# A change to a kernel

A Trainium2 kernel in Tile. Each change is traced through the code before it is run; then its result is given, and at the end why.

## The inputs

From the reference program:

~~~python
D_MODEL = 2048
BATCH = 1
SEQ = 256
DEPTH = 1
GRID_W = 64
CTX_LEN = 256
HEAD_DIM = 128
N_Q_HEADS = 16
N_KV_HEADS = 4
Q_PER_KV = N_Q_HEADS // N_KV_HEADS
WINDOW = 128
BLOCK = 128
ROPE_THETA = 10000.0
GLA_HEADS = 4
GLA_DK = D_MODEL // 2 // GLA_HEADS
GLA_DV = D_MODEL // GLA_HEADS
GLA_LOWRANK = 16
GLA_GATE_NORM = 16.0
GLA_CHUNK = 64
D_FF = 5632
CONV_W = 3
EPS = 1e-6
ATTN_WIDTH = N_Q_HEADS * HEAD_DIM
KV_WIDTH = N_KV_HEADS * HEAD_DIM
GLA_K_WIDTH = GLA_HEADS * GLA_DK
GLA_V_WIDTH = GLA_HEADS * GLA_DV
IN_SPLITS = (ATTN_WIDTH, KV_WIDTH, KV_WIDTH, GLA_K_WIDTH, GLA_K_WIDTH, GLA_V_WIDTH, GLA_V_WIDTH,
             GLA_LOWRANK, GLA_LOWRANK, D_MODEL, D_MODEL)
IN_WIDTH = sum(IN_SPLITS)
kernel_name = "hybrid_swa_gla_convffn_prefix_dit"
_drawn_inputs = setup_inputs
def setup_inputs(seed: int = 0) -> dict:
    key = jax.random.key(seed)
    ks = jax.random.split(key, 24)
    D, L = D_MODEL, DEPTH
    def nrm(k, shape, s):
        return jax.random.normal(k, shape, jnp.float32) * s
    return {
        "x": nrm(ks[0], (BATCH, SEQ, D), 1.0),
        "c": nrm(ks[1], (BATCH, D), 1.0),
        "ctx": nrm(ks[2], (BATCH, CTX_LEN, D), 1.0),
        "c_ctx": nrm(ks[3], (D,), 1.0),
        "w_mod": nrm(ks[4], (L, D, 6 * D), 0.5 * D ** -0.5),
        "b_mod": nrm(ks[5], (L, 6 * D), 0.02),
        "g_mix": 1.0 + nrm(ks[6], (L, D), 0.05),
        "w_in": nrm(ks[7], (L, D, IN_WIDTH), D ** -0.5),
        "q_norm": 1.0 + nrm(ks[8], (L, HEAD_DIM), 0.05),
        "k_norm": 1.0 + nrm(ks[9], (L, HEAD_DIM), 0.05),
        "attn_sink": nrm(ks[10], (L, N_Q_HEADS), 0.5),
        "w_gate_f": nrm(ks[11], (L, GLA_LOWRANK, GLA_K_WIDTH), GLA_LOWRANK ** -0.5),
        "b_gate_f": nrm(ks[12], (L, GLA_K_WIDTH), 0.1),
        "w_gate_b": nrm(ks[13], (L, GLA_LOWRANK, GLA_K_WIDTH), GLA_LOWRANK ** -0.5),
        "b_gate_b": nrm(ks[14], (L, GLA_K_WIDTH), 0.1),
        "gla_norm": 1.0 + nrm(ks[15], (L, GLA_DV), 0.05),
        "w_attn_o": nrm(ks[16], (L, ATTN_WIDTH, D), ATTN_WIDTH ** -0.5),
        "w_gla_o": nrm(ks[17], (L, GLA_V_WIDTH, D), GLA_V_WIDTH ** -0.5),
        "w_out": nrm(ks[18], (L, D, D), D ** -0.5),
        "g_ffn": 1.0 + nrm(ks[19], (L, D), 0.05),
        "w_up": nrm(ks[20], (L, D, 2 * D_FF), D ** -0.5),
        "conv_w": nrm(ks[21], (L, CONV_W, 2 * D_FF), CONV_W ** -0.5),
        "conv_b": nrm(ks[22], (L, 2 * D_FF), 0.02),
        "w_down": nrm(ks[23], (L, D_FF, D), D_FF ** -0.5),
    }
def setup_inputs(seed=0):
    import zlib
    import numpy as np
    out = dict(_drawn_inputs(seed))
    spreads = {}
    factors = {'b_mod': 2.771,
     'g_mix': 4.929,
     'q_norm': 8.0,
     'k_norm': 8.0,
     'attn_sink': 8.0,
     'w_gate_f': 3.885,
     'b_gate_f': 8.0,
     'w_gate_b': 4.315,
     'b_gate_b': 8.0,
     'gla_norm': 8.0,
     'g_ffn': 3.663,
     'conv_b': 8.0}
    for name, (base, spread) in spreads.items():
        noise = np.random.default_rng([zlib.crc32(name.encode()), seed]).standard_normal(out[name].shape)
        drawn = base * np.exp(spread * noise) if base else spread * noise
        out[name] = __import__('jax').numpy.asarray(drawn.astype(out[name].dtype))
    for name, factor in factors.items():
        out[name] = (out[name] * factor).astype(out[name].dtype)
    return out
~~~

## The kernel

This version passes the check below. Parts that the changes do not touch are left out, as marked.

~~~python
from contextlib import ExitStack
import numpy as np
import concourse.bass as bass
import concourse.tile as tile
from concourse import mybir
F32 = mybir.dt.float32
F32R = mybir.dt.float32r
U8 = mybir.dt.uint8
AF = mybir.ActivationFunctionType
ALU = mybir.AluOpType
AX = mybir.AxisListType
PSUM = bass.MemoryType.PSUM
P = 128
D = 2048
T = 256
KT = D // P
HD = 128
GRID_W = 64
EPS = 1e-6
NEG = -3.0e38
QA, KA, VA, QB, KB, VB, RB = 0, 2048, 2560, 3072, 4096, 5120, 7168
LR, GA, GB = 9216, 9248, 11296
NCOL = 128 + 4 * 88 + 16
MODB = [(0, 1), (1, 1)] + [(t, 2) for t in range(2, 16, 2)]
DFF = 5632
SCALE = HD ** -0.5
def layer_kernel(ctx, tc, A, out):
    nc = tc.nc
    V, S, G, PE = nc.vector, nc.scalar, nc.gpsimd, nc.tensor
    pool = lambda *a, **k: ctx.enter_context(tc.tile_pool(*a, **k))
    cst = pool(name="cst", bufs=1)
    big = pool(name="big", bufs=16)
    wr = pool(name="wr", bufs=7)
    wh = pool(name="wh", bufs=3)
    f2 = pool(name="f2", bufs=1)
    sm = pool(name="sm", bufs=4)
    dram = pool(name="dram", bufs=1, space=bass.MemoryType.DRAM)
    acc = pool(name="acc", bufs=4, space=PSUM)
    ps = pool(name="ps", bufs=1, space=PSUM)
    w_in = A["w_in"][0]
    w_mod = A["w_mod"][0]
    F2_BUFS = {"fa": 4, "fb": 4, "fc": 6, "mod": 2}
    def M(name, shape, dt=F32):
        return big.tile(shape, dt, name=name, tag="M")
    def W2(tag, name, shape, dt=F32):
        return f2.tile(shape, dt, name=name, tag=tag, bufs=F2_BUFS[tag])
    def bank(name, shape=(P, 512), side=False):
        return ps.tile(list(shape), F32, name=name, tag="side" if side else "main", bufs=3 if side else 1)
    def split(hi, lo, src):
        S.activation(hi, src, AF.Copy)
        V.tensor_tensor(lo, src, hi.bitcast(F32), op=ALU.subtract)
    last, pin = [None], [None]
    def mm(*a, **k):
        last[0] = PE.matmul(*a, **k).ins
    def after(i):
        if pin[0] is not None:
            tc.add_manual_dep(i.ins, pin[0].name, mybir.DependencyInfo(
                mybir.DependencyClass.NoSync, mybir.DependencyReason.DATA), reason="place among the products")
        return i
    def mm_b(*a, **k):
        return after(PE.matmul(*a, **k))
    def turn_b(*a):
        return after(PE.transpose(*a))
    chain = [None]
    def load(dst, src):
        d = nc.sync.dma_start(dst, src).ins
        if chain and chain[-1] is None:
            chain[:] = [d]
        elif chain:
            tc.add_manual_dep(d, chain[-1].name, mybir.DependencyInfo(
                mybir.DependencyClass.NoSync, mybir.DependencyReason.DATA), reason="order of loads")
            chain[:] = [d]
        return d
    cT = sm.tile([P, KT, 2], F32, name="cT", tag="t128", bufs=2)
    nc.scalar.dma_start(cT, A["k_cT"])
    sel = cst.tile([P, 34], F32, name="sel")
    nc.scalar.dma_start(sel, A["k_sel"])
    cols = cst.tile([P, NCOL], F32, name="cols")
    nc.scalar.dma_start(cols, A["k_cols"])
    ident = cst.tile([P, P], F32, name="ident")
    G.dma_start(ident, A["k_ident"])
    ones = cst.tile([P, P], F32, name="ones")
    V.memset(ones, 1.0)
    cS = W2("fb", "cS", [P, KT, 32])
    V.memset(cS, 0.0)
    ccol = cst.tile([P, KT], F32, name="ccol")
    silu_c = S.activation(cS[:, :, 0:2], cT, AF.Silu)
    with tc.issue_after(silu_c.ins):
        S.preload_act_table_set("natural_log_exp_and_others")
    V.tensor_copy(ccol, cS[:, :, 0])
    bmod, gmix, gffn = cols[:, 0:96], cols[:, 96:112], cols[:, 112:128]
    cw0, cw1, cw2, cb = (cols[:, 128 + 88 * i:216 + 88 * i] for i in range(4))
    nbg = cols[:, 480:496]
    bsc1 = cst.tile([P, KT], F32, name="bsc1")
    V.tensor_scalar(bsc1, bmod[:, 16:32], 1.0, None, op0=ALU.add)
    bg_steps = []
    bg_rate = [0.0, 0.0]
    beside = []
    later = []
    def defer(n, fn):
        later.append([n, fn])
    def flush():
        while later:
            later.pop(0)[1]()
    def tick():
        pin[0] = last[0]
        for e in later:
            e[0] -= 1
        due = [e for e in later if e[0] < 0]
        later[:] = [e for e in later if e[0] >= 0]
        for e in due:
            e[1]()
        if beside:
            beside[2] += beside[1]
            while beside[2] >= 1.0:
                beside[2] -= 1.0
                next(beside[0], None)
        bg_rate[1] += bg_rate[0]
        while bg_rate[1] >= 1.0 and bg_steps:
            bg_rate[1] -= 1.0
            bg_steps.pop(0)()
        pin[0] = None
    def wload(src):
        n = src.shape[0] // P
        raw = wr.tile([P, 2, 512], F32, name="raw", tag="raw")
        load(raw[:, 0:n, :], src.rearrange("(c p) d -> p c d", p=P))
        return raw
    def wsplit(src):
        raw = wload(src)
        with tc.high_priority():
            hi = wh.tile([P, 2, 512], F32R, name="whi", tag="whi")
            lo = wh.tile([P, 2, 512], F32R, name="wlo", tag="wlo")
            n = src.shape[0] // P
            split(hi[:, 0:n, :], lo[:, 0:n, :], raw[:, 0:n, :])
        return hi, lo
    def proj_nat(w, r0, c0, kts, lhs, evac, get=wsplit):
        banks = [acc.tile([P, 512], F32, name="acc", tag="acc") for _ in lhs]
        for k0 in kts[::2]:
            tick()
            nk = min(2, kts[-1] + 1 - k0)
            hi, lo = get(w[r0 + k0 * P:r0 + (k0 + nk) * P, c0:c0 + 512])
            for i, l in enumerate(lhs):
                for k in range(nk):
                    kt = k0 + k
                    ahi, alo = l(kt)
                    mm(banks[i], ahi, hi[:, k, :], start=(kt == kts[0]), stop=False)
                    mm(banks[i], alo, hi[:, k, :], start=False, stop=False)
            for i, l in enumerate(lhs):
                for k in range(nk):
                    kt = k0 + k
                    mm(banks[i], l(kt)[0], lo[:, k, :], start=False, stop=(kt == kts[-1]))
        for i in range(len(lhs)):
            evac(i, banks[i])
    def proj_T(w, c0, kts, rhs, evac, get=wsplit):
        n = len(rhs)
        per = 2 // n
        banks = [acc.tile([P, 512], F32, name="acc", tag="acc") for _ in range(4 // per)]
        for k0 in kts[::2]:
            tick()
            nk = min(2, kts[-1] + 1 - k0)
            hi, lo = get(w[k0 * P:(k0 + nk) * P, c0:c0 + 512])
            for part in range(2):
                for f in range(4):
                    for k in range(nk):
                        kt = k0 + k
                        w_ = (lo if part else hi)[:, k, f * P:(f + 1) * P]
                        for i, r in enumerate(rhs):
                            b = (f % per) if n == 1 else i
                            o = banks[f // per][:, b * T:(b + 1) * T]
                            ahi, alo = r(kt)
                            mm(o, w_, ahi, start=(kt == kts[0] and b == 0 and part == 0),
                                      stop=(kt == kts[-1] and part == 1), skip_group_check=True)
                            if part == 0:
                                mm(o, w_, alo, start=False, stop=False, skip_group_check=True)
        for i in range(len(banks)):
            evac(i, banks[i])
    def proj_pair(w, c0, kts, pair, banks, evac):
        for k0 in kts[::2]:
            tick()
            nk = min(2, kts[-1] + 1 - k0)
            hi, lo = wsplit(w[k0 * P:(k0 + nk) * P, c0:c0 + 512])
            for f in range(4):
                for k in range(nk):
                    mm(banks[f], hi[:, k, f * P:(f + 1) * P], pair(k0 + k),
                              start=(k0 + k == kts[0]), stop=False, skip_group_check=True)
            for f in range(4):
                for k in range(nk):
                    mm(banks[f][:, 0:T], lo[:, k, f * P:(f + 1) * P], pair(k0 + k)[:, 0, :],
                              start=False, stop=(k0 + k == kts[-1]), skip_group_check=True)
        for f in range(4):
            evac(f, banks[f])
    ALL = list(range(KT))
    def mod_both(b):
        t0, n = MODB[b]
        w = 2 * n * P
        nk = 2048 // w
        src = A[f"k_wm{b}"]
        raws, a = [], []
        def get(i):
            raw = M("mraw", [P, nk, w])
            load(raw, src[i].rearrange("p (k w) -> p k w", k=nk))
            raws.append(raw)
        def step(i):
            if i == 0:
                a.append(bank(f"pm{b}", (P, w), side=True))
            for k in range(nk):
                kt = i * nk + k
                q = 32 * (kt % 4)
                PE.matmul(a[0][q:q + 32, :], cS[:, kt, :], raws[i][:, k, :], start=(kt < 4), stop=(kt >= 12))
            if i == 16 // nk - 1:
                tr = W2("fb", "mtr", [P, w])
                V.tensor_copy(tr, a[0])
                pc = bank(f"pcol{b}", (P, 2, n, 2))
                for part in range(2):
                    for j in range(n):
                        PE.matmul(pc[:, part, j, :], tr[:, (part * n + j) * P:(part * n + j + 1) * P], sel[:, 0:2],
                                  start=True, stop=True)
                for part, dst, add in ((0, shift1, bmod), (1, scale1, bsc1)):
                    d = dst[:, :, t0:t0 + n]
                    V.tensor_tensor(d, pc[:, part].rearrange("p n s -> p s n"),
                                    add[:, t0:t0 + n].unsqueeze(1).to_broadcast([P, 2, n]), op=ALU.add)
                d = scale1[:, :, t0:t0 + n]
                V.tensor_tensor(d, d, gmix[:, t0:t0 + n].unsqueeze(1).to_broadcast([P, 2, n]), op=ALU.mult)
        n_ = 16 // nk
        return [lambda i=i: get(i) for i in range(n_)], [lambda i=i: step(i) for i in range(n_)]
    def mod_latent(parts, put=lambda fn: defer(3, fn)):
        seq = [(part, dst, j, k0) for part, dst in parts for j in range(4) for k0 in range(0, KT, 2)]
        raws, a = {}, []
        def get(i):
            if i < len(seq) and i not in raws:
                part, _, j, k0 = seq[i]
                c0 = part * D + j * 512
                raws[i] = wload(w_mod[k0 * P:k0 * P + 256, c0:c0 + 512])
        def step(i):
            part, dst, j, k0 = seq[i]
            get(i)
            get(i + 1)
            if k0 == 0:
                a[:] = [W2("mod", "macc", [P, 512])]
            raw = raws[i]
            for k in range(2):
                kt = k0 + k
                if kt == 0:
                    V.tensor_scalar(a[0], raw[:, 0, :], ccol[:, 0:1], None, op0=ALU.mult)
                else:
                    V.scalar_tensor_tensor(a[0], raw[:, k, :], ccol[:, kt:kt + 1], a[0],
                                           op0=ALU.mult, op1=ALU.add)
            if k0 == KT - 2:
                tr = W2("mod", "mtr", [P, 16, 32])
                V.transpose(tr.rearrange("p a c -> p (a c)"), a[0])
                rs = sm.tile([P, 16], F32, name="mrs", tag="mrs", bufs=2)
                V.tensor_reduce(rs, tr, op=ALU.add, axis=AX.X)
                def out():
                    pc = bank("pcl", (32, 16))
                    mm_b(pc, sel[:, 0:32], rs, start=True, stop=True)
                    pv = pc.rearrange("p (a b) -> p b a", b=4)
                    d = dst[:, 4 * j:4 * j + 4]
                    for b4 in range(4):
                        V.tensor_copy(d[32 * b4:32 * b4 + 32, :], pv[:, b4, :])
                    b0 = part * 16 + j * 4
                    V.tensor_tensor(d, d, bmod[:, b0:b0 + 4], op=ALU.add)
                put(out)
        return [lambda i=i: step(i) for i in range(len(seq))]
    def rows_from_cols(name, col):
        pt = bank("pt_" + name, (KT, P), side=True)
        turn_b(pt, col, ident)
        row = sm.tile([KT, P], F32, name="row", tag="t128", bufs=2)
        S.activation(row, pt, AF.Copy)
        d = dram.tile([KT, P], F32, name="d" + name)
        G.dma_start(d, row)
        r = M(name, [P, D])
        G.dma_start(r, d.rearrange("k p -> (k p)").partition_broadcast(P))
        return r
    shift1 = cst.tile([P, 2, KT], F32, name="shift1")
    scale1 = cst.tile([P, 2, KT], F32, name="scale1")
    shift2 = cst.tile([P, KT], F32, name="shift2")
    scale2 = cst.tile([P, KT], F32, name="scale2")
    gcol1 = cst.tile([P, KT], F32, name="gcol1")
    gcol2 = cst.tile([P, KT], F32, name="gcol2")
    def rms_scale(ss, n, shape):
        v = sm.tile(shape, F32, name="msq", tag="msq")
        r = sm.tile(shape, F32, name="rstd", tag="rstd")
        t = sm.tile(shape, F32, name="newt", tag="newt")
        V.tensor_scalar(v, ss, 1.0 / n, EPS, op0=ALU.mult, op1=ALU.add)
        S.activation(r, v, AF.Ln)
        S.activation(r, r, AF.Exp, scale=-0.5)
        V.tensor_tensor(t, r, r, op=ALU.mult)
        V.tensor_tensor(t, t, v, op=ALU.mult)
        V.tensor_scalar(t, t, -0.5, 1.5, op0=ALU.mult, op1=ALU.add)
        V.tensor_tensor(r, r, t, op=ALU.mult)
        return r
    def token_rows(tag, name, cols):
        pr = bank("pr", (P, T), side=True)
        for t in range(2):
            dg = sm.tile([P, P], F32, name="dg", tag="t128", bufs=2)
            V.tensor_scalar(dg, ident, cols[:, t:t + 1], None, op0=ALU.mult)
            PE.matmul(pr[:, t * P:(t + 1) * P], ones[:, 0:P], dg, start=True, stop=True)
        r = W2(tag, name, [P, T])
        S.activation(r, pr, AF.Copy)
        return r
    groups = [(0, 1), (1, 1), (2, 2), (4, 4), (8, 4), (12, 4)]
    xr, rrow1 = [], []
    def load_tokens(s):
        ps_ = bank("pss", (P, T), side=True)
        src = A["k_cxT" if s else "k_xT"]
        for h in range(2):
            x_ = M(f"xr{s}{h}", [P, 8, T])
            load(x_, src[h])
            xr.append(x_)
            sq = M("sq", [P, 8, T])
            for g in range(2):
                k4 = slice(4 * g, 4 * g + 4)
                if g:
                    V.tensor_tensor(sq[:, k4, :], x_[:, k4, :], x_[:, k4, :], op=ALU.mult)
                else:
                    S.activation(sq[:, k4, :], x_[:, k4, :], AF.Square)
                for k in range(4 * g, 4 * g + 4):
                    PE.matmul(ps_, ones[:, 0:P], sq[:, k, :], start=(h == 0 and k == 0), stop=(h == 1 and k == 7))
        vt = W2("fb", "vt", [P, 2, T])
        v, t = vt[:, 0, :], vt[:, 1, :]
        r = W2("fa", f"rrow{s}", [P, T])
        V.tensor_scalar(v, ps_, 1.0 / D, EPS, op0=ALU.mult, op1=ALU.add)
        S.activation(r, v, AF.Ln)
        S.activation(r, r, AF.Exp, scale=-0.5)
        V.tensor_tensor(t, r, r, op=ALU.mult)
        V.tensor_tensor(t, t, v, op=ALU.mult)
        V.tensor_scalar(t, t, -0.5, 1.5, op0=ALU.mult, op1=ALU.add)
        V.tensor_tensor(r, r, t, op=ALU.mult)
        rrow1.append(r)
    def h_tok(s, t):
        return lambda kt: (hh[s][kt // 8][:, kt % 8, t * P:(t + 1) * P],
                           hl[s][kt // 8][:, kt % 8, t * P:(t + 1) * P])
    def h_all(s):
        return lambda kt: (hh[s][kt // 8][:, kt % 8, :], hl[s][kt // 8][:, kt % 8, :])
    h_x = [h_tok(0, 0), h_tok(0, 1)]
    h_xc = h_x + [h_tok(1, 0), h_tok(1, 1)]
    def affine_split(hi, lo, xk, row, scale, shift):
        V.scalar_tensor_tensor(xk, xk, scale, row, op0=ALU.mult, op1=ALU.mult)
        S.activation(hi, xk, AF.Identity, bias=shift)
        V.scalar_tensor_tensor(lo, xk, shift, hi.bitcast(F32), op0=ALU.add, op1=ALU.subtract)
    def affine_group(s, t0, n):
        for kt in range(t0, t0 + n):
            if kt % 8 == 0:
                hh[s].append(M(f"h{s}{kt // 8}hi", [P, 8, T], F32R))
                hl[s].append(M(f"h{s}{kt // 8}lo", [P, 8, T], F32R))
            xk = xr[2 * s + kt // 8][:, kt % 8, :]
            affine_split(hh[s][kt // 8][:, kt % 8, :], hl[s][kt // 8][:, kt % 8, :], xk, rrow1[s],
                         scale1[:, s, kt:kt + 1], shift1[:, s, kt:kt + 1])
    def add_to(dst, first):
        def evac(i, b):
            if first:
                S.activation(dst(i), b, AF.Copy)
            else:
                V.tensor_tensor(dst(i), dst(i), b, op=ALU.add)
        return evac
    hh, hl = [[], []], [[], []]
    mods = [mod_both(b) for b in range(len(MODB))]
    of_group = [[b for b, (t, _) in enumerate(MODB) if t0 <= t < t0 + n] for t0, n in groups]
    def mods_of(g):
        return [f for b in of_group[g] for gs in zip(*mods[b]) for f in gs]
    for gi, (t0, n) in enumerate(groups):
        kts = ALL[t0:t0 + n]
        if gi == 0:
            load_tokens(0)
            for f in mods_of(0):
                f()
        while bg_steps:
            bg_steps.pop(0)()
        if gi + 1 < len(groups):
            bg_steps.extend(mods_of(gi + 1))
            ticks = 6 if gi == 0 else 4 * ((n + 1) // 2)
            bg_rate[:] = [1.3 * len(bg_steps) / ticks + 0.01, 0.0]
        affine_group(0, t0, n)
        if gi == 0:
            qb0 = [W2("fc", "qb0", [P, 512]) for _ in range(4)]
        for j in range(2):
            proj_T(w_in, QB + j * 512, kts, [h_all(0)], add_to(lambda i, j=j: qb0[2 * j + i], gi == 0))
        if gi == 0:
            kbt = M("kb0", [P, 4, 512])
            vb0 = M("vb0", [P, 4, 512])
            kept = {}
            def once(key):
                def get(src):
                    if key not in kept:
                        kept[key] = wsplit(src)
                    return kept[key]
                return get
            for s in range(2):
                if s:
                    load_tokens(1)
                    affine_group(1, t0, n)
                def k_evac(i, b, s=s):
                    S.activation(kbt[:, 2 * i:2 * i + 2, s * T:(s + 1) * T], b.rearrange("p (f t) -> p f t", f=2),
                                 AF.Copy)
                proj_T(w_in, KB, kts, [h_all(s)], k_evac, once("k"))
                proj_nat(w_in, 0, VB, kts, h_xc[2 * s:2 * s + 2],
                         add_to(lambda i, s=s: vb0[:, 2 * s + i, :], True), once("v"))
        else:
            affine_group(1, t0, n)
            proj_T(w_in, KB, kts, [h_all(0), h_all(1)], add_to(lambda i: kbt[:, i, :], False))
            proj_nat(w_in, 0, VB, kts, h_xc, add_to(lambda i: vb0[:, i, :], False))
    chain.clear()
    V.tensor_scalar(nbg, nbg, -1.0, None, op0=ALU.mult)
    lmask = cst.tile([P, 7, P], U8, name="lmask")
    lm = M("lm", [P, 7, P])
    G.dma_start(lm, A["k_lmask"])
    V.tensor_copy(lmask, lm)
    wtm = M("wtm", [P, 1024])
    for j in range(4):
        G.dma_start(wtm[32 * j:32 * j + 16, :], A["w_gate_f"][0])
        G.dma_start(wtm[32 * j + 16:32 * j + 32, :], A["w_gate_b"][0])
    wgl = M("wgl", [P, 2048], F32R)
    wg = wgl[:, 0:1024]
    lr = wgl[:, 1024:2048].rearrange("p (d t) -> p d t", d=2)
    S.activation(wg, wtm, AF.Copy)
    V.tensor_tensor(wg[64:P, :], wtm[64:P, :], wg[64:P, :].bitcast(F32), op=ALU.subtract)
    wlr = W2("fb", "wlr", [P, KT, 32])
    G.dma_start(wlr, A["k_wlr"])
    pl = bank("plr")
    for k4 in range(4):
        for s in range(2):
            for part in (hh, hl):
                for k in range(4):
                    kt = 4 * k4 + k
                    PE.matmul(pl[32 * k:32 * k + 32, s * T:(s + 1) * T], wlr[:, kt, :],
                              part[s][kt // 8][:, kt % 8, :].bitcast(F32),
                              start=(k4 == 0 and s == 0 and part is hh),
                              stop=(k4 == 3 and part is hl), skip_group_check=True)
    lrp = W2("fb", "lrp", [P, 512])
    S.activation(lrp, pl, AF.Copy)
    pl = bank("plr2")
    for j in range(4):
        PE.matmul(pl[32 * j:32 * j + 32, :], sel[:, 0:32], lrp, start=True, stop=True)
    for d in range(2):
        mk = sel[:, 32 + d:33 + d]
# ... lines 436 to 440 left out
    ssg = sm.tile([P, 4, 2], F32, name="ssg", bufs=1)
    og = []
    def q_evac(half):
        def eq(i, b):
            S.activation(qbt[:, half * 4 + 2 * i:half * 4 + 2 * i + 2, :],
                         b.rearrange("p (f t) -> p f t", f=2), AF.Copy, scale=1.0 / 16)
        return eq
    def gla_A(h, kb, qb, res):
# ... lines 449 to 451 left out
        R = M("segs", [P, 4, 2, T])
        PF, SB, SX, PX = (R[:, i] for i in range(4))
        G.memset(R[:, 2:4], 0.0)
        gc = []
        for d in range(2):
            g_ = W2("fc", "gc", [P, 2, T])
            for dt in range(2):
                f = 2 * h + dt
                pz = bank("pz", side=True)
                mm_b(pz, wg[:, f * P:(f + 1) * P], lr[:, d, :], start=True, stop=True)
                b = nbg[:, d * 8 + f:d * 8 + f + 1]
                e = W2("fb", "ge", [P, 512])
# ... lines 464 to 466 left out
                S.activation(e, e, AF.Exp, scale=-1.0)
                S.activation(e, e, AF.Ln, bias=ones[:, 0:1])
                V.tensor_tensor((PF if d == 0 else SB)[:, dt, :], mn[:, 0:T], e[:, 0:T], op=ALU.add)
                G.tensor_tensor(g_[:, dt, :], mn[:, T:2 * T], e[:, T:2 * T], op=ALU.add)
            gc.append(g_)
            yield
        at = sm.tile([P, 2, P], F32, name="at", tag="at", bufs=1)
        pa = bank("pa", (P, 2, P), side=True)
        for t in range(2):
            for dt in range(2):
                mm_b(pa[:, t, :], k_[:, dt, t * P:(t + 1) * P], q_[:, dt, t * P:(t + 1) * P],
                          start=(dt == 0), stop=(dt == 1))
        V.tensor_scalar(at, pa, 2.0, None, op0=ALU.mult)
        def halves(x, m):
            v = x.rearrange("p d (n two h) -> p (d n) two h", two=2, h=m)
            return v[:, :, 0, :], v[:, :, 1, :]
        def products(lv, q2, k2):
            pa = bank("pa", (P, 2, P), side=True)
            for t in range(2):
                tq = t if lv < 7 else 1 - t
                for dt in range(2):
                    mm_b(pa[:, t, :], k2[:, dt, t * P:(t + 1) * P],
                              q2[:, dt, tq * P:(tq + 1) * P], start=(dt == 0), stop=(dt == 1))
            if lv < 7:
                V.copy_predicated(at, lmask[:, lv:lv + 1, :].to_broadcast([P, 2, P]), pa)
            else:
                split(ats[0][:, 0], ats[0][:, 1], at)
                split(ats[1][:, 0], ats[1][:, 1], pa)
        ats = [W2("fc", "ats", [P, 2, 2, P], F32R) for _ in range(2)]
        for lv in range(8):
            m = 1 << lv
# ... lines 498 to 525 left out
        q3 = W2("fa", "q3", [P, 2, T])
        for dst, e in ((q2, PF), (q3, SB)):
            S.activation(dst, e, AF.Exp, scale=-1.0 / 16)
            V.tensor_tensor(dst, dst, q_, op=ALU.mult)
        kf = W2("fa", "kf", [P, 2, T])
        kg = W2("fa", "kg", [P, 2, T])
        tot = sm.tile([P, 2], F32, name="tot", tag="tot", bufs=2)
        one = ones[:, 0:1].to_broadcast([P, T])
        for dt in range(2):
            V.tensor_tensor_scan(kf[:, dt, :], one, gc[0][:, dt, :], 0.0, op0=ALU.mult, op1=ALU.add)
            V.memset(kg[:, dt, 0:1], 0.0)
            V.tensor_tensor_scan(kg[:, dt, 1:T], ones[:, 0:1].to_broadcast([P, T - 1]), gc[1][:, dt, 0:T - 1], 0.0,
                                 op0=ALU.mult, op1=ALU.add)
        V.tensor_scalar(tot, kf[:, :, T - 1], -1.0 / 16, None, op0=ALU.mult)
        for dt in range(2):
            S.activation(kf[:, dt, :], kf[:, dt, :], AF.Exp, scale=1.0 / 16, bias=tot[:, dt:dt + 1])
        S.activation(kg, kg, AF.Exp, scale=-1.0 / 16)
        V.tensor_tensor(kf, kf, kc, op=ALU.mult)
        V.tensor_tensor(kg, kg, kc, op=ALU.mult)
        yield
        yield
        pa = bank("pa", (P, 2, T), side=True)
        for t in range(2):
            for i, (kk, qq) in enumerate(((kf, q2), (kg, q3))):
                for dt in range(2):
                    mm_b(pa[:, t, :], kk[:, dt, t * P:(t + 1) * P], qq[:, dt, :],
                              start=(i == 0 and dt == 0), stop=(i == 1 and dt == 1))
        atc = [W2("fc", "atc", [P, 2, T], F32R) for _ in range(2)]
        split(atc[0], atc[1], pa)
        res.extend((ats, atc))
    def gla_o(h, a, vh, vl):
        ats, atc = a
        if h % 2 == 0:
            og.append(M(f"og{h}", [P, 2, 2, 512]))
        for t in range(2):
            po = bank("po", side=True)
            n = 0
            for s in range(4):
                if s < 2:
                    i = 0 if s == t else 1
                    ah, al = ats[i][:, 0, s, :], ats[i][:, 1, s, :]
                else:
                    ah = atc[0][:, s - 2, t * P:(t + 1) * P]
                    al = atc[1][:, s - 2, t * P:(t + 1) * P]
                for x_, y_ in ((ah, vh), (ah, vl), (al, vh)):
                    mm_b(po, x_, y_[:, s, :], start=(n == 0), stop=(n == 11))
                    n += 1
            S.activation(og[h // 2][:, h % 2, t, :], po, AF.Copy)
            junk = W2("fb", "junk", [P, 512])
            S.activation(junk, po, AF.Square, accum_out=ssg[:, h, t:t + 1])
    def v_block(c0, name):
        vh, vl = M(name + "h", [P, 4, 512], F32R), M(name + "l", [P, 4, 512], F32R)
        proj_nat(w_in, 0, c0, ALL, h_xc, lambda i, b: split(vh[:, i, :], vl[:, i, :], b))
        return vh, vl
    bg_steps.extend(mod_latent(((3, shift2), (4, scale2), (2, gcol1))))
    bg_rate[:] = [0.3, 0.0]
    qbt = M("qb", [P, 8, T])
    for i in range(4):
        q_evac(i // 2)(i % 2, qb0[i])
    def with_gla(h, kb, block):
        res = []
        beside[:] = [gla_A(h, kb, qbt, res), 1.65, 0.0]
        v = block()
        for _ in beside[0]:
            pass
        beside.clear()
        return res, v
    def kb_block():
        kb = M("kb1", [P, 4, 512])
        proj_T(w_in, KB + 512, ALL, [h_all(0), h_all(1)], lambda i, b: S.activation(kb[:, i, :], b, AF.Copy))
        return kb
    a, kb1 = with_gla(0, kbt, kb_block)
    v = M("v0h", [P, 4, 512], F32R), M("v0l", [P, 4, 512], F32R)
    for i in range(4):
        split(v[0][:, i, :], v[1][:, i, :], vb0[:, i, :])
    gla_o(0, a, *v)
    for h in (1, 2, 3):
        a, v = with_gla(h, kb1 if h > 1 else kbt, lambda h=h: v_block(VB + h * 512, f"v{h}"))
        gla_o(h, a, *v)
    att = M("att", [P, 2048])
# ... lines 606 to 608 left out
    G.dma_start(amask, A["k_amask"])
    rope = W2("fc", "rope", [P, 2, 2, P])
    G.dma_start(rope, A["k_rope"])
    norms = W2("fb", "norms", [P, 2, P])
    G.dma_start(norms[:, 0, :], A["q_norm"][0].partition_broadcast(P))
    G.dma_start(norms[:, 1, :], A["k_norm"][0].partition_broadcast(P))
    sink = cst.tile([P, 16], F32, name="sink")
# ... lines 616 to 622 left out
    def norm_rope(b, r, t, tag):
        y = W2(tag, "y", [P, 4, P])
        S.activation(y, b.rearrange("p (h d) -> p h d", h=4), AF.Copy)
        sq = W2("fc", "sq", [P, 512])
        S.activation(sq, y.rearrange("p h d -> p (h d)"), AF.Square)
        s4 = sm.tile([P, 4], F32, name="s4", tag="s4")
        V.tensor_reduce(s4, sq.rearrange("p (h d) -> p h d", h=4), op=ALU.add, axis=AX.X)
        r4 = rms_scale(s4, HD, [P, 4])
        V.tensor_tensor(y, y, r4.unsqueeze(2).to_broadcast([P, 4, P]), op=ALU.mult)
        z = sq.rearrange("p (h d) -> p h d", h=4)
        if r is None:
            V.tensor_tensor(z, y, norms[:, 1:2, :].to_broadcast([P, 4, P]), op=ALU.mult)
            return z
# ... lines 636 to 639 left out
        V.tensor_tensor(z, z, y, op=ALU.add)
        return z
    kTh, kTl = M("kTh", [P, 4, 512], F32R), M("kTl", [P, 4, 512], F32R)
    def ka_evac(i, b):
        z = norm_rope(b, rk if i < 2 else None, i % 2, "fa")
        def turn():
            pt = bank("ptk", (P, 4, P))
            for h in range(4):
                turn_b(pt[:, h, :], z[:, h, :], ident)
            split(kTh[:, :, i * P:(i + 1) * P], kTl[:, :, i * P:(i + 1) * P], pt)
        defer(2 + i, turn)
    bg_rate[0] = 1.6
    proj_nat(w_in, 0, KA, ALL, h_xc, ka_evac)
    vah, val = v_block(VA, "va")
    oh, ol = [], []
    def qa_block(g):
        qT = M("qT", [P, 2, 4, T], F32R)
        def evac(t, b):
            z = norm_rope(b, rq, t, "fc")
            def turn():
                pt = bank("ptq", (P, 4, P))
                for h in range(4):
                    turn_b(pt[:, h, :], z[:, h, :], ident)
                split(qT[:, 0, :, t * P:(t + 1) * P], qT[:, 1, :, t * P:(t + 1) * P], pt)
            defer(2 + t, turn)
        proj_nat(w_in, 0, QA + g * 512, ALL, h_x, evac)
        return qT
    def attend(g, qT):
        if g % 2 == 0:
            oh.append(M(f"oh{g}", [P, 8, T], F32R))
            ol.append(M(f"ol{g}", [P, 8, T], F32R))
        for t in range(2):
            mx = sm.tile([P, 4], F32, name="mx", tag="mx")
            es = sm.tile([P, 4], F32, name="es", tag="es")
            ds_ = sm.tile([P, 4], F32, name="ds", tag="ds")
            sc = []
            for h in range(4):
                qh, ql = (qT[:, i, h, t * P:(t + 1) * P] for i in range(2))
                pS = bank("pS", side=True)
                mm_b(pS, qh, kTh[:, g, :], start=True, stop=False)
                mm_b(pS, qh, kTl[:, g, :], start=False, stop=False)
# ... lines 681 to 720 left out
    def ga_block():
        proj_nat(w_in, 0, GA, ALL, h_x, lambda t, b: S.activation(m1[0][t], b, AF.Copy))
# ... lines 723 to 725 left out
        for _ in beside[0]:
# ... lines 727 to 733 left out
    gl = [M(f"gl{i}", [P, 8, T], F32R) for i in range(2)]
    def to_T(src, hi, lo, j, t):
        pt = bank("pto", (P, 4, P), side=True)
        for k in range(4):
            turn_b(pt[:, k, :], src[:, k * P:(k + 1) * P], ident)
        q4 = slice((j % 2) * 4, (j % 2) * 4 + 4)
        split(hi[j // 2][:, q4, t * P:(t + 1) * P], lo[j // 2][:, q4, t * P:(t + 1) * P], pt)
    for j in range(4):
        def rb_evac(t, b, j=j):
            o_ = og[j // 2][:, j % 2, t, :]
            s_ = W2("fc", "sr", [P, 512])
            S.activation(s_, b, AF.Silu)
            V.scalar_tensor_tensor(o_, o_, rg[:, j, t:t + 1], glan, op0=ALU.mult, op1=ALU.mult)
            V.tensor_tensor(s_, s_, o_, op=ALU.mult)
            defer(3 + t, lambda: to_T(s_, gh, gl, j, t))
        proj_nat(w_in, 0, RB + j * 512, ALL, h_x, rb_evac)
    def tok(hi, lo, t):
        return lambda kt: (hi[kt // 8][:, kt % 8, t * P:(t + 1) * P],
                           lo[kt // 8][:, kt % 8, t * P:(t + 1) * P])
# ... lines 753 to 761 left out
        def at_evac(t, b, a1=a1, j=j):
            if j == 0:
                S.activation(a1[t], a1[t], AF.Sigmoid)
            V.tensor_tensor(a1[t], b, a1[t], op=ALU.mult)
# ... lines 766 to 768 left out
        def mg_evac(t, b, j=j, a1=a1, a2=a2):
            V.tensor_tensor(a2[t], b, a2[t], op=ALU.mult)
            V.tensor_tensor(a2[t], a2[t], a1[t], op=ALU.add)
            defer(3 + t, lambda: to_T(a2[t], mh, ml, j, t))
# ... lines 773 to 782 left out
    ss1 = sm.tile([P, 2, 4], F32, name="ss1", bufs=1)
# ... lines 784 to 790 left out
            def turn():
                pt = bank("ptx1", (P, 4, P), side=True)
                for k in range(4):
                    turn_b(pt[:, k, :], x1[t][:, j * 512 + k * P:j * 512 + (k + 1) * P], ident)
                dst = x1T[j // 2][:, (j % 2) * 4:(j % 2) * 4 + 4, t * P:(t + 1) * P]
                S.activation(dst, pt, AF.Copy)
# ... lines 797 to 799 left out
    s1 = sm.tile([P, 2], F32, name="s1", bufs=1)
    V.tensor_reduce(s1, ss1, op=ALU.add, axis=AX.X)
    r1 = rms_scale(s1, D, [P, 2])
    V.scalar_tensor_tensor(scale2, scale2, 1.0, gffn, op0=ALU.add, op1=ALU.mult)
    rrow = token_rows("fb", "rrow", r1)
    h2 = [M(f"h2{i}", [P, 4, 2, T], F32R) for i in range(4)]
    for kt in range(KT):
        xk = x1T[kt // 8][:, kt % 8, :]
        affine_split(h2[kt // 4][:, kt % 4, 0, :], h2[kt // 4][:, kt % 4, 1, :], xk, rrow,
                     scale2[:, kt:kt + 1], shift2[:, kt:kt + 1])
    sums = []
    bg_steps.extend(mod_latent([(5, gcol2)], sums.append))
    bg_rate[:] = [0.36, 0.0]
    def up_banks(side):
        if side == 0:
            while sums:
                defer(3, sums.pop(0))
            return [acc.tile([P, 512], F32, name="acc", tag="acc") for _ in range(4)]
        return [bank("accs", side=(f > 0)) for f in range(4)]
# ... lines 819 to 856 left out
            def dn_evac(t, b, j=j, half=half, gate2=gate2):
                js = slice(j * 512, (j + 1) * 512)
                y = W2("fc", "yd", [P, 512])
                V.tensor_tensor(y, b, gate2[:, js], op=ALU.mult)
                if half == 0:
                    V.tensor_tensor(x1[t][:, js], x1[t][:, js], y, op=ALU.add)
                else:
                    V.tensor_tensor(y, x1[t][:, js], y, op=ALU.add)
                    nc.sync.dma_start(out[0, t * P:(t + 1) * P, js], y)
# ... lines 866 to 902 left out
    for b, (t0, n) in enumerate(MODB):
# ... lines 904 to 908 left out
_INS = ["x", "w_mod", "w_in", "q_norm", "k_norm", "attn_sink",
        "w_gate_f", "w_gate_b", "gla_norm", "w_attn_o", "w_gla_o", "w_out",
        "w_up", "w_down"]
def kernel(**inputs):
# ... lines 913 to 920 left out
    for name, v in data.items():
        a = np.ascontiguousarray(v)
        arrays[f"in_{name}"] = a
        aps[name] = nc.dram_tensor(f"in_{name}", a.shape, mybir.dt.from_np(a.dtype), kind="ExternalInput").ap()
    out = nc.dram_tensor("out_0", (1, T, D), F32, kind="ExternalOutput").ap()
# ... lines 926 to 931 left out
~~~

## The check

Each version is built for the chip and then run in the instruction-level simulator with its race detector on. The run must end, and the outputs must be finite and agree with the reference within bounds. A version can fail by a data race, a semaphore race, a deadlock, NaN or inf, wrong values, a read of memory that it has not written, or a refusal by the build. The simulator fills memory that was never written with NaN and refuses most reads of bytes that still belong to an earlier tile. Tile gives a tile its slot at its first write; tiles of one tag take their slots in the order in which the code first writes them, while other ready work may be reordered; a deadlock over slots is found when the kernel is built. The race detector takes semaphore waits and drains, with what follows from them, as order. Queue order serves between TensorE's matmuls and transposes, except in the row-tile case below; on another engine it does not order a compute instruction's write after an earlier compute instruction's read, whatever the distance. It also counts as data races, when nothing orders them, two engines on one PSUM bank and 32-partition quadrant, reads included; two matmuls from different row tiles of one tiling mode into one bank and quadrant; and two Pool instructions in which different Q7 cores both read or both write the same 16 partitions, the cores being counted from each operand's start partition. A wait on an engine's compute instruction covers its earlier compute instructions. Most reads of SBUF or PSUM bytes last written under another tensor's name are refused, padding included.

## Change 1, to the kernel above

~~~diff
--- before.py
+++ after.py
@@ -18,6 +18,7 @@
 GRID_W = 64
 EPS = 1e-6
 NEG = -3.0e38
+ORDERED = (mybir.EngineType.PE, mybir.EngineType.DVE, mybir.EngineType.Activation)
 QA, KA, VA, QB, KB, VB, RB = 0, 2048, 2560, 3072, 4096, 5120, 7168
 LR, GA, GB = 9216, 9248, 11296
 NCOL = 128 + 4 * 88 + 16
@@ -61,6 +62,16 @@
         return after(PE.matmul(*a, **k))
     def turn_b(*a):
         return after(PE.transpose(*a))
+    def here():
+        return len(nc.cur_bb.bb.instructions)
+    def in_order(start):
+        before = {}
+        for i in nc.cur_bb.bb.instructions[start:]:
+            if i.engine in ORDERED:
+                if i.engine in before:
+                    tc.add_manual_dep(i, before[i.engine].name, mybir.DependencyInfo(
+                        mybir.DependencyClass.NoSync, mybir.DependencyReason.DATA), reason="order of the program")
+                before[i.engine] = i
     chain = [None]
     def load(dst, src):
         d = nc.sync.dma_start(dst, src).ins
@@ -76,23 +87,17 @@
     sel = cst.tile([P, 34], F32, name="sel")
     nc.scalar.dma_start(sel, A["k_sel"])
     cols = cst.tile([P, NCOL], F32, name="cols")
-    nc.scalar.dma_start(cols, A["k_cols"])
+    nc.scalar.dma_start(cols[:, 0:112], A["k_cols"][:, 0:112])
+    G.dma_start(cols[:, 112:NCOL], A["k_cols"][:, 112:NCOL])
     ident = cst.tile([P, P], F32, name="ident")
     G.dma_start(ident, A["k_ident"])
     ones = cst.tile([P, P], F32, name="ones")
-    V.memset(ones, 1.0)
     cS = W2("fb", "cS", [P, KT, 32])
-    V.memset(cS, 0.0)
     ccol = cst.tile([P, KT], F32, name="ccol")
-    silu_c = S.activation(cS[:, :, 0:2], cT, AF.Silu)
-    with tc.issue_after(silu_c.ins):
-        S.preload_act_table_set("natural_log_exp_and_others")
-    V.tensor_copy(ccol, cS[:, :, 0])
     bmod, gmix, gffn = cols[:, 0:96], cols[:, 96:112], cols[:, 112:128]
     cw0, cw1, cw2, cb = (cols[:, 128 + 88 * i:216 + 88 * i] for i in range(4))
     nbg = cols[:, 480:496]
     bsc1 = cst.tile([P, KT], F32, name="bsc1")
-    V.tensor_scalar(bsc1, bmod[:, 16:32], 1.0, None, op0=ALU.add)
     bg_steps = []
     bg_rate = [0.0, 0.0]
     beside = []
@@ -125,8 +130,8 @@
         raw = wr.tile([P, 2, 512], F32, name="raw", tag="raw")
         load(raw[:, 0:n, :], src.rearrange("(c p) d -> p c d", p=P))
         return raw
-    def wsplit(src):
-        raw = wload(src)
+    def wsplit(src, raw=None):
+        raw = raw or wload(src)
         with tc.high_priority():
             hi = wh.tile([P, 2, 512], F32R, name="whi", tag="whi")
             lo = wh.tile([P, 2, 512], F32R, name="wlo", tag="wlo")
@@ -301,21 +306,22 @@
     groups = [(0, 1), (1, 1), (2, 2), (4, 4), (8, 4), (12, 4)]
     xr, rrow1 = [], []
     def load_tokens(s):
+        for h in range(2):
+            xr.append(M(f"xr{s}{h}", [P, 8, T]))
+            load(xr[-1], A["k_cxT" if s else "k_xT"][h])
+    def token_sums(s):
         ps_ = bank("pss", (P, T), side=True)
-        src = A["k_cxT" if s else "k_xT"]
         for h in range(2):
-            x_ = M(f"xr{s}{h}", [P, 8, T])
-            load(x_, src[h])
-            xr.append(x_)
-            sq = M("sq", [P, 8, T])
-            for g in range(2):
-                k4 = slice(4 * g, 4 * g + 4)
-                if g:
-                    V.tensor_tensor(sq[:, k4, :], x_[:, k4, :], x_[:, k4, :], op=ALU.mult)
-                else:
-                    S.activation(sq[:, k4, :], x_[:, k4, :], AF.Square)
-                for k in range(4 * g, 4 * g + 4):
-                    PE.matmul(ps_, ones[:, 0:P], sq[:, k, :], start=(h == 0 and k == 0), stop=(h == 1 and k == 7))
+            x_ = xr[2 * s + h]
+            sa = wr.tile([P, 4, T], F32, name="sqa", tag="raw")
+            sb = wr.tile([P, 4, T], F32, name="sqb", tag="raw")
+            S.activation(sa, x_[:, 0:4, :], AF.Square)
+            V.tensor_tensor(sb, x_[:, 4:8, :], x_[:, 4:8, :], op=ALU.mult)
+            V.tensor_tensor(sb, sb, sa, op=ALU.add)
+            for k in range(4):
+                PE.matmul(ps_, ones[:, 0:P], sb[:, k, :], start=(h == 0 and k == 0), stop=(h == 1 and k == 3))
+        return ps_
+    def token_factors(s, ps_):
         vt = W2("fb", "vt", [P, 2, T])
         v, t = vt[:, 0, :], vt[:, 1, :]
         r = W2("fa", f"rrow{s}", [P, T])
@@ -338,18 +344,22 @@
         V.scalar_tensor_tensor(xk, xk, scale, row, op0=ALU.mult, op1=ALU.mult)
         S.activation(hi, xk, AF.Identity, bias=shift)
         V.scalar_tensor_tensor(lo, xk, shift, hi.bitcast(F32), op0=ALU.add, op1=ALU.subtract)
-    def affine_group(s, t0, n):
+    def affine_group(ss, t0, n):
         for kt in range(t0, t0 + n):
-            if kt % 8 == 0:
-                hh[s].append(M(f"h{s}{kt // 8}hi", [P, 8, T], F32R))
-                hl[s].append(M(f"h{s}{kt // 8}lo", [P, 8, T], F32R))
-            xk = xr[2 * s + kt // 8][:, kt % 8, :]
-            affine_split(hh[s][kt // 8][:, kt % 8, :], hl[s][kt // 8][:, kt % 8, :], xk, rrow1[s],
-                         scale1[:, s, kt:kt + 1], shift1[:, s, kt:kt + 1])
+            for s in ss:
+                if kt % 8 == 0:
+                    hh[s].append(M(f"h{s}{kt // 8}hi", [P, 8, T], F32R))
+                    hl[s].append(M(f"h{s}{kt // 8}lo", [P, 8, T], F32R))
+                xk = xr[2 * s + kt // 8][:, kt % 8, :]
+                affine_split(hh[s][kt // 8][:, kt % 8, :], hl[s][kt // 8][:, kt % 8, :], xk, rrow1[s],
+                             scale1[:, s, kt:kt + 1], shift1[:, s, kt:kt + 1])
     def add_to(dst, first):
         def evac(i, b):
             if first:
-                S.activation(dst(i), b, AF.Copy)
+                if i % 2:
+                    V.tensor_copy(dst(i), b)
+                else:
+                    S.activation(dst(i), b, AF.Copy)
             else:
                 V.tensor_tensor(dst(i), dst(i), b, op=ALU.add)
         return evac
@@ -358,47 +368,86 @@
     of_group = [[b for b, (t, _) in enumerate(MODB) if t0 <= t < t0 + n] for t0, n in groups]
     def mods_of(g):
         return [f for b in of_group[g] for gs in zip(*mods[b]) for f in gs]
+    qb0 = [W2("fc", "qb0", [P, 512]) for _ in range(4)]
+    kbt = M("kb0", [P, 4, 512])
+    vb0 = M("vb0", [P, 4, 512])
+    def sources(t0, n):
+        return [w_in[t0 * P:(t0 + n) * P, c0:c0 + 512] for c0 in (QB, QB + 512, KB, VB)]
+    opened = here()
+    V.memset(ones, 1.0)
+    V.memset(cS, 0.0)
+    silu_c = S.activation(cS[:, :, 0:2], cT, AF.Silu)
+    with tc.issue_after(silu_c.ins):
+        S.preload_act_table_set("natural_log_exp_and_others")
+    load_tokens(0)
+    load_tokens(1)
+    for f in mods[0][0]:
+        f()
+    sums = [token_sums(s) for s in range(2)]
+    raw0 = [(src, wload(src)) for src in sources(0, 1)]
+    for f in mods[1][0]:
+        f()
+    raw1 = [(src, wload(src)) for src in sources(1, 1)[:2]]
+    for s in range(2):
+        token_factors(s, sums[s])
+    V.tensor_copy(ccol, cS[:, :, 0])
+    V.tensor_scalar(bsc1, bmod[:, 16:32], 1.0, None, op0=ALU.add)
+    for f in mods[0][1]:
+        f()
+    ready = []
+    def next_split(raws):
+        src, raw = raws.pop(0)
+        ready.append(wsplit(src, raw))
+    def take(_):
+        return ready.pop(0)
+    first, more = True, []
+    for gi in range(2):
+        kts = [gi]
+        if gi == 0:
+            next_split(raw0)
+        affine_group((0, 1), gi, 1)
+        if gi == 0:
+            next_split(raw0)
+            next_split(raw0)
+        raws = (raw0 + raw1 + more) if gi == 0 else raws
+        for j in range(2):
+            proj_T(w_in, QB + j * 512, kts, [h_all(0)], add_to(lambda i, j=j: qb0[2 * j + i], gi == 0), take)
+            if raws:
+                next_split(raws)
+        if gi == 0:
+            raws += [(src, wload(src)) for src in sources(1, 1)[2:]]
+        else:
+            mods[2][0].pop(0)()
+        proj_T(w_in, KB, kts, [h_all(0), h_all(1)], add_to(lambda i: kbt[:, i, :], gi == 0), take)
+        if raws:
+            next_split(raws)
+        if gi == 0:
+            for f in mods[1][1]:
+                f()
+        proj_nat(w_in, 0, VB, kts, h_xc, add_to(lambda i: vb0[:, i, :], gi == 0), take)
+        if raws:
+            next_split(raws)
+    in_order(opened)
     for gi, (t0, n) in enumerate(groups):
+        if gi < 2:
+            continue
         kts = ALL[t0:t0 + n]
-        if gi == 0:
-            load_tokens(0)
-            for f in mods_of(0):
+        if gi == 2:
+            for f in mods[2][0]:
                 f()
+            bg_steps.extend(mods[2][1])
         while bg_steps:
             bg_steps.pop(0)()
         if gi + 1 < len(groups):
             bg_steps.extend(mods_of(gi + 1))
-            ticks = 6 if gi == 0 else 4 * ((n + 1) // 2)
+            ticks = 4 * ((n + 1) // 2)
             bg_rate[:] = [1.3 * len(bg_steps) / ticks + 0.01, 0.0]
-        affine_group(0, t0, n)
-        if gi == 0:
-            qb0 = [W2("fc", "qb0", [P, 512]) for _ in range(4)]
+        affine_group((0,), t0, n)
         for j in range(2):
-            proj_T(w_in, QB + j * 512, kts, [h_all(0)], add_to(lambda i, j=j: qb0[2 * j + i], gi == 0))
-        if gi == 0:
-            kbt = M("kb0", [P, 4, 512])
-            vb0 = M("vb0", [P, 4, 512])
-            kept = {}
-            def once(key):
-                def get(src):
-                    if key not in kept:
-                        kept[key] = wsplit(src)
-                    return kept[key]
-                return get
-            for s in range(2):
-                if s:
-                    load_tokens(1)
-                    affine_group(1, t0, n)
-                def k_evac(i, b, s=s):
-                    S.activation(kbt[:, 2 * i:2 * i + 2, s * T:(s + 1) * T], b.rearrange("p (f t) -> p f t", f=2),
-                                 AF.Copy)
-                proj_T(w_in, KB, kts, [h_all(s)], k_evac, once("k"))
-                proj_nat(w_in, 0, VB, kts, h_xc[2 * s:2 * s + 2],
-                         add_to(lambda i, s=s: vb0[:, 2 * s + i, :], True), once("v"))
-        else:
-            affine_group(1, t0, n)
-            proj_T(w_in, KB, kts, [h_all(0), h_all(1)], add_to(lambda i: kbt[:, i, :], False))
-            proj_nat(w_in, 0, VB, kts, h_xc, add_to(lambda i: vb0[:, i, :], False))
+            proj_T(w_in, QB + j * 512, kts, [h_all(0)], add_to(lambda i, j=j: qb0[2 * j + i], False))
+        affine_group((1,), t0, n)
+        proj_T(w_in, KB, kts, [h_all(0), h_all(1)], add_to(lambda i: kbt[:, i, :], False))
+        proj_nat(w_in, 0, VB, kts, h_xc, add_to(lambda i: vb0[:, i, :], False))
     chain.clear()
     V.tensor_scalar(nbg, nbg, -1.0, None, op0=ALU.mult)
     lmask = cst.tile([P, 7, P], U8, name="lmask")
~~~

### Trace

1. The diff, in order.
 - `ORDERED`, `here`, `in_order`: NoSync edges between neighbouring PE, DVE and Activation instructions.
 - `cols`: one DMA becomes two, columns 0:112 and 112:496.
 - The memsets, the Silu, `ccol` and `bsc1` move later.
 - `wsplit` takes an optional `raw`.
 - `load_tokens` splits into loads, `token_sums` (squares now under tag "raw") and `token_factors`.
 - `affine_group` takes a tuple of streams; `add_to(first)` alternates engines.
 - Groups 0 and 1 become a hand-written block with `ready`, `take` and `next_split`; the old loop starts at group 2.

2. `cols` DMAs. 0:112 and 112:NCOL meet without a gap. `bmod` and `gmix` lie in the first; `gffn`, `cw*`, `cb` and `nbg` (480:496) lie in the second. NCOL = 128+352+16 = 496, so each column has a writer. The two writes are disjoint.

3. Moved initialisers. Are `ones`, `cS`, `ccol` or `bsc1` read before being written? `ones` is first read by the `token_sums` matmuls, after `V.memset(ones, 1.0)`. `cS` is read by `mods[0][1]`, after the memset and the Silu. `bsc1` is written just before `mods[0][1]`, whose `step` reads it. `ccol` is read only in `mod_latent`. All closed.

4. Token sums. Formerly 8 matmuls per half, now `sb` = square of chunks 4..7 plus `sa` = square of chunks 0..3, then 4 matmuls. start is h=0,k=0 and stop is h=1,k=3. The total over 16 chunks is unchanged up to rounding. A [P,4,256] fp32 tile is 4096 bytes per partition, exactly a [P,2,512] raw tile.

5. Tag "raw", 7 slots. First writes in code order: 8 squares (1 to 8), `raw0` (9 to 12), `raw1` (13, 14), the two late loads (15, 16). Square 8 needs tile 1, released by the first `V.tensor_tensor(sb, sb, sa)`, which comes earlier on DVE. Tile 9 needs tile 2, released by the first four PE matmuls; these need only `ones` and the first token load, which precedes in the load chain. Tile 14 needs 7, released by the last sums. Tile 16 needs 9, released by the first split, before affine. No wait points at something ordered behind it.

6. Tag "M", 16 slots. xr ×4, `mraw` b0 ×2 ([P,8,256]: n=1, w=256, nk=8), b1 ×2, h ×4, `kbt`, `vb0` make 14. `mods[2][0].pop(0)()` makes 15. At group 2 the other three gets are 16, 17 and 18; 17 and 18 need the b0 `mraw` tiles, last read by `mods[0][1]`. Later groups keep the old order.

7. PSUM. "side" has 3: pss0, pss1, pm0, then pm1 needs pss0, which `token_factors(0)` reads before. pm0 is released by its DVE copy. "main" has 1: pcol0 is read by DVE in `mods[0][1]`, and pcol1 comes later. acc holds 4: two QB blocks of 2 banks, then KB 4, then VB 4. Each evac precedes, on ACT and DVE, anything that depends on the next block. No cycle.

8. Split queue against `wh` (3 slots per tag). Before the first product: splits QB, QB+512, KB. `raws` = [VB0, QB1, QB1+512]. j=0 takes QB0, then split 4 (VB0) needs slot 1, freed by the product just emitted. j=1 takes QB0+512, split 5 = QB1. The late loads append KB1, VB1. KB takes KB0, split 6 = QB1+512. VB takes VB0, split 7 = KB1. For gi=1, j=0 takes QB1, split 8 = VB1 needs 5, just read. Then QB1+512, KB1 and VB1 are taken. Each `get` receives the weights its call names. With in-order chains, could `tc.high_priority()` put a split ahead of its evac? The edges prevent that inside the block; past it, one tag's first writes keep code order.

9. Half-filled tiles. `n = src.shape[0] // P` = 1, and `nk = min(2, kts[-1] + 1 - k0)` = 1 for kts=[0] and [1]. Writes and reads both stay in index 0. No unwritten half is read.

10. `kbt` layout. Old evac for stream s wrote `kbt[:, 2 * i:2 * i + 2, :]` at s*T. New `proj_T` with n=2 has per=1 and 4 banks; bank f holds stream b at b*T, copied to `kbt[:, f, :]`. Same layout. `start` is set only at b=0 and part 0: the Trainium skill's PSUM page says it clears the whole bank's bits, and b=1 then overwrites where clear. The b=0 start is issued first in each bank. Good.

11. `add_to`: odd banks go to DVE, even to ACT, writing disjoint slices. The source banks differ, so two engines do not meet on one bank. All outputs are fp32 in SBUF.

12. Modulation order. `scale1` column 0 is written by `mods[0][1]` before affine kt=0. Column 1 is written by `mods[1][1]`, during gi=0, before `affine_group((0, 1), 1, 1)`. Columns 2,3: `mods[2][0]` has its first get popped, the remaining three run at group 2, and `mods[2][1]` drains through `while bg_steps` before the affine. Of group 2, `of_group` names only b=2 (t=2), so nothing is run twice or missed. Groups 3 to 5 are scheduled by `mods_of(gi + 1)` as before.

13. In-order edges. Every edge points from a later instruction to an earlier one in program order, so with steps 5 to 8 there is no cycle. The ACT-queue DMAs were issued before `opened`. Does a NoSync edge weaken a true dependency between neighbours, such as `V.tensor_tensor(t, r, r)` followed by `V.tensor_tensor(t, t, v)`? On DVE queue order is not enough: the Trainium skill's VectorE page warns of stale same-engine reads. Tile records its own dependencies from accesses; the edge is an addition by its call form. How duplicates merge is not printed, so no fault can be shown, only a residual risk.

14. Names. `sums` is rebound to `[]` after its use here and before `up_banks`. `raws` is defined at gi=0 before gi=1 reads it. `raw or wload(src)` rests on a tile handle being true; a handle with a length of 128 would be true too. `tick` finds `beside`, `later` and `bg_steps` empty in the block. `fc` holds four `qb0`, and `fb` holds `cS`, two `vt` and an `mtr`: four of four, with later ones waiting on `vt0`, already read.

15. Weighing. No data fault or slot cycle appears. The riskiest new piece is `in_order`, duplicating edges over real dependencies; the line `mybir.DependencyClass.NoSync` only adds order in the program's own direction. The riskiest new tile reuse is squares in tag "raw", closed by the add and matmuls preceding the loads' consumers. The expectation is a pass.

Verdict before the run: it passes the check (chance of passing: 81 in 100).

### Result

The version passed the check.

## Why change 1 passed

A near version deadlocked:

~~~text
DeadlockException: Deadlock detected!
Tile sqb_140 (needed by I-142, InstTensorTensor from kernel.py::319) is waiting for a slot of tag 'raw' of pool 'wr' (bufs=7); all of that tag's slots are held by raw_122, raw_124, raw_126, raw_128, raw_134, raw_136, sqa_139.
If the tiles on a line above must be live at the same time, raise bufs= for their tag or give some of them another tag.
  line 975, in kernel: with tile.TileContext(nc) as tc:
~~~

From that version to this one:

~~~diff
--- before.py
+++ after.py
@@ -384,9 +384,9 @@
     for f in mods[0][0]:
         f()
+    sums = [token_sums(s) for s in range(2)]
     raw0 = [(src, wload(src)) for src in sources(0, 1)]
     for f in mods[1][0]:
         f()
     raw1 = [(src, wload(src)) for src in sources(1, 1)[:2]]
-    sums = [token_sums(s) for s in range(2)]
     for s in range(2):
         token_factors(s, sums[s])
~~~

The tightest place is tag "raw", with `bufs=7`. In the passing order `sums = [token_sums(s) for s in range(2)]` comes before `raw0` and `raw1`. The eight squares use the seven slots first. Each `sqa` is freed by `V.tensor_tensor(sb, sb, sa, op=ALU.add)` and each `sqb` by its four matmuls. None of these needs a weight tile, so the four `raw0` and two `raw1` tiles follow as slots come free.

In the near version the six weight tiles were written first. The message lists exactly six `raw_` tiles plus `sqa_139` as holders, with `sqb_140` waiting. `sqa_139` is freed only by the add, which writes `sqb_140`. The six weight tiles are freed only by their splits, written later, after `sums`. `in_order(opened)` ties each DVE instruction to the one before it, so a split's subtraction cannot pass the waiting square. The message names the slots; the part played by those edges is read from the code, and the near order without them is not run.

The deciding rule comes from the stated slot behaviour and the code: a tile takes its slot at first write, and tiles of one tag do so in code order.

On a chip. No chip run of this version is shown, and a pass in the simulator leaves that open.

The trace in hindsight. Step 5 decided it: it placed the squares at 1 to 8 and the weights after them, and found that no slot waits on something ordered behind it. Recounted, its 16 tiles, the 18 "M" tiles of step 6 and the eight splits of step 8 agree with the code. Step 13 left open how duplicate edges merge with true dependencies, and step 14 rested on `raw or wload(src)` taking a tile as true; the pass settles the first for the build and the simulator. The trace did not say how little room the "raw" order leaves: six weight tiles ahead of the sums leave one slot for a pair that needs two.

To carry over. When temporaries move into a tag shared with prefetched tiles and an explicit engine order is added, count the tiles first written before each temporary, and, where they are as many as the tag's `bufs` or more, check that enough of them to leave a slot are freed by something that is not ordered after that temporary's own instruction.
